# A change to a kernel

A Trainium2 kernel in Tile. Each change is traced through the code before it is run; then its result is given, and at the end why.

## The inputs

From the reference program:

~~~python
D_MODEL = 1024
BATCH = 1
SEQ = 1024
DEPTH = 2
N_MIXERS = 2
SSD_D_INNER = 2 * D_MODEL
SSD_HEAD_DIM = 64
SSD_N_HEADS = SSD_D_INNER // SSD_HEAD_DIM
SSD_N_GROUPS = 4
SSD_HEADS_PER_GROUP = SSD_N_HEADS // SSD_N_GROUPS
SSD_D_STATE = 128
SSD_D_CONV = 4
SSD_CHUNK = 128
SSD_CONV_DIM = SSD_D_INNER + 2 * SSD_N_GROUPS * SSD_D_STATE
SSD_D_IN_PROJ = SSD_D_INNER + SSD_CONV_DIM + SSD_N_HEADS
ATT_HEAD_DIM = 64
ATT_HEADS_PER_GROUP = 8
ATT_PATTERNS = ((128, 1), (512, 4), (2048, 16))
ATT_N_GROUPS = len(ATT_PATTERNS)
ATT_QKV_DIM = ATT_N_GROUPS * 3 * ATT_HEADS_PER_GROUP * ATT_HEAD_DIM
ATT_OUT_DIM = ATT_HEADS_PER_GROUP * ATT_HEAD_DIM
ROPE_THETA = 500000.0
ROPE_DIM = ATT_HEAD_DIM // 4
MOE_N_GROUPS = 4
MOE_EXPERTS_PER_GROUP = 8
MOE_N_EXPERTS = MOE_N_GROUPS * MOE_EXPERTS_PER_GROUP
MOE_TOP_K = 2
MOE_HIDDEN = 512
MOE_BLOCK = 128
DEEPNORM_ALPHA = (2 * DEPTH) ** 0.25
DEEPNORM_BETA = (8 * DEPTH) ** -0.25
LN_EPS = 1e-5
RMS_EPS = 1e-5
NEG_INF = -1e30
~~~

## The kernel

This version passes the check below. Parts that the changes do not touch are left out, as marked.

~~~python
import math
from contextlib import ExitStack
from itertools import cycle
import numpy as np
import concourse.bass as bass
import concourse.tile as tile
from concourse import mybir
from concourse.masks import make_identity
from concourse._compat import with_exitstack
F32 = mybir.dt.float32
F32R = mybir.dt.float32r
I32 = mybir.dt.int32
BF = mybir.dt.bfloat16
AF = mybir.ActivationFunctionType
ALU = mybir.AluOpType
AX = mybir.AxisListType
PSUM = bass.MemoryType.PSUM
DRAM = bass.MemoryType.DRAM
P = 128
D = 1024
T = 1024
NT = T // P
KD = D // P
NH = 32
INNER = 2048
CONVD = 3072
EPS = 1e-5
ALPHA2 = 2.0
ALPHA = ALPHA2 ** 0.5
LAG = 2
CL = "mm"
CG = "S"
AG = "sm"
LAG5 = 2
ATT_LAT = 1000
# ... lines 36 to 42 stand in the diff
SLOTS = ("jcbdg01hfei2a3", "cebdgfha01ij23")
# ... lines 44 to 50 stand in the diff
LATE = (0, 0)
XACT = (0, 1)
EXTRA = 4
HB = 3
# ... lines 55 to 62 stand in the diff
MP = (1, 3)
C_FIN = 1
C_TAIL = 1
A_FIN = 0
A_TAIL = 1
def dap(ap, off, dims):
    return bass.AP(tensor=ap.tensor, offset=ap.offset + off, ap=[list(d) for d in dims])
def token_rows(ap, run, width, per=1, base=0):
    t0, step = run
    return dap(ap, t0 * per * width + base, [[step * per * width, P], [1, width]])
def behind(tc, *insts):
    ctx = ExitStack()
    for i in insts:
        ctx.enter_context(tc.issue_after(i.ins))
    return ctx
class Pools:
    def __init__(self, rest, **names):
        self.rest, self.names = rest, names
    def tile(self, shape, dtype, name, **kw):
        return self.names.get(name, self.rest).tile(shape, dtype, name=name, **kw)
class Threads:
    def __init__(self):
        self.now, self.live = 0.0, []
    def add(self, gen, rank):
        at = sum(it[3] <= rank for it in self.live)
        self.live.insert(at, [gen, self.now, None, rank])
    def run(self):
        while self.live:
            best = None
            for it in self.live:
                if it[2] is not None and not it[2]():
# ... lines 94 to 100 left out
            assert best is not None, "every thread waits"
# ... lines 102 to 112 left out
class Common:
    def __init__(self, nc, pool):
        self.ident = pool.tile([P, P], F32, name="ident")
        make_identity(nc, self.ident)
        self.ones = pool.tile([P, P], F32, name="ones")
        nc.gpsimd.memset(self.ones, 1.0)
        self.ones_b = pool.tile([P, P], BF, name="ones_b")
        nc.gpsimd.memset(self.ones_b, 1.0)
        self.striu_b = pool.tile([P, P], BF, name="striu_b")
        nc.gpsimd.affine_select(out=self.striu_b, in_=self.ones_b, compare_op=ALU.is_gt, fill=0.0, base=0,
                                pattern=[[1, P]], channel_multiplier=-1)
        self.down = pool.tile([P, 12], F32, name="down")
        nc.gpsimd.iota(self.down[:, 0:4], pattern=[[-1, 4]], base=4, channel_multiplier=0,
                       allow_small_or_imprecise_dtypes=True)
        nc.gpsimd.iota(self.down[:, 4:12], pattern=[[-1, 8]], base=8, channel_multiplier=0,
                       allow_small_or_imprecise_dtypes=True)
        self.mhalf = pool.tile([P, 1], F32, name="mhalf")
        nc.gpsimd.memset(self.mhalf, -0.5)
        self.iotap = pool.tile([P, P], F32, name="iotap")
        nc.gpsimd.iota(self.iotap, pattern=[[1, P]], base=0, channel_multiplier=0,
                       allow_small_or_imprecise_dtypes=True)
        self.iota = self.iotap[:, 0:32]
        self.triu = pool.tile([P, P], F32, name="triu")
        nc.gpsimd.affine_select(out=self.triu, in_=self.ones, compare_op=ALU.is_ge, fill=0.0, base=0,
                                pattern=[[1, P]], channel_multiplier=-1)
def split(nc, hi, lo, src, eng=None):
    return (nc.scalar.activation(hi, src, AF.Copy),
            (eng or nc.vector).tensor_tensor(lo, src, hi.bitcast(F32), op=ALU.subtract))
def mm3(nc, out, sh, sl, mh, ml, first, last):
    nc.tensor.matmul(out, lhsT=sh, rhs=mh, start=first, stop=False)
    nc.tensor.matmul(out, lhsT=sh, rhs=ml, start=False, stop=False)
    return nc.tensor.matmul(out, lhsT=sl, rhs=mh, start=False, stop=last)
def layer_norm(nc, cm, pool, dst, src, g, b, last=False, eng=None):
    st = pool.tile([P, 2, 6], F32, name="ln_st", bufs=2)
# ... lines 147 to 157 left out
    nc.scalar.activation(src, src, AF.Identity, scale=mv[:, 3:4], bias=mv[:, 2:3])
    (eng or nc.vector).tensor_tensor(src, src, g, op=ALU.mult)
    nc.gpsimd.tensor_tensor(dst, src, b, op=ALU.add)
def ssd_phase(tc, cm, x, w_in, conv_w, conv_b, dt_bias, a_log, d_skip, norm_w, w_out, ln_g, ln_b, router):
# ... lines 162 to 166 left out
    with ctx:
        cp, lp, hp, ep, xp, fp, rp, sp = [ctx.enter_context(tc.tile_pool(name=f"a_{n}", bufs=2, reuse_waits="tile"))
                                          for n in "const late high early conv front raw scan".split()]
        sp = Pools(sp, acc=lp, yh=lp, cv_t=ep, cv_v=ep, BT=xp, CT=xp, xs=xp, Bt=fp, E=fp, zc=fp, zs=rp)
        wp = Pools(xp, xth=lp, xtl=lp, wh=hp, wr=rp)
        dr = ctx.enter_context(tc.tile_pool(name="a_dram", bufs=1, space=DRAM))
        ps = ctx.enter_context(tc.tile_pool(name="a_ps", bufs=1, reuse_waits="tile", space=PSUM))
        def pmm(shape, name="mm", bufs=3):
            return ps.tile(shape, F32, name=name, bufs=bufs)
        st = {}
        acc = {}
# ... lines 178 to 181 left out
                xt = acc[h, c] = sp.tile([P, D], F32, name="acc", bufs=4)
            st["load"] = nc.sync.dma_start(xt, x[(4 * h + c) * P:(4 * h + c + 1) * P, :])
            return xt
        def load(src):
            wr = wp.tile([P, src.shape[0] // P, src.shape[1]], F32, name="wr", bufs=3)
            nc.sync.dma_start(wr, src.rearrange("(k p) n -> p k n", p=P))
            return wr
# ... lines 189 to 197 left out
        pt = pmm([P, 512], "tr", 1)
# ... lines 199 to 203 left out
        pt = pmm([P, 512], "tr", 1)
# ... lines 205 to 295 left out
            wh = wp.tile(list(wr.shape), F32R, name="wh", bufs=2)
            wl = wp.tile(list(wr.shape), F32R, name="wl", bufs=2)
# ... lines 298 to 327 left out
            y = sp.tile([P, 512], F32, name=dst, bufs=8 if dst == "xs" else 2)
# ... lines 329 to 345 left out
                    acc[h, c] = sp.tile([P, D], F32, name="acc", bufs=4)
# ... lines 347 to 372 left out
            def raw(i):
                if i >= len(gemms):
                    return None
                u = gemms[i]
                if u[0] == "out":
                    return scaled(u[2], slice(u[3] * 256, u[3] * 256 + 256))
                c0 = 512 * u[2] + u[3] * P if u[0] == "z" else INNER + u[3] * P
                return load(w_in[:, c0:c0 + P])
# ... lines 381 to 420 left out
        def scan(h, g, lat):
# ... lines 422 to 465 left out
            def middle(c):
                cc = slice(c * P, (c + 1) * P)
                E, ecs, zc, xr, xrd = S[c]
                first = h == 0 and c == 0
# ... lines 470 to 505 left out
            def back(c):
                yh, yl, sq = S.pop(c)
                pr = pmm([P, 1], "sm", 1)
# ... lines 509 to 524 left out
        def done(h, c):
# ... lines 526 to 528 left out
            yield from st["emit"](4 * h + c, a, lambda: sp.tile([P, 4, P], F32, name="hf", bufs=2),
# ... lines 530 to 532 left out
        def last_weights():
            wh = wp.tile([P, 4, D], F32R, name="xth", bufs=1)
            wl = wp.tile([P, 4, D], F32R, name="xtl", bufs=1)
            for n in range(4):
                ns = slice(n * 256, (n + 1) * 256)
                split(nc, wh[:, :, ns], wl[:, :, ns], scaled(3, ns))
            return wh, wl
        def last(c, wh, wl):
            yield lambda: len(st["y", 1, 3]) > c and "streamed" in st
            yh, yl, rstd = st["y", 1, 3][c]
            for n in range(2):
                ns = slice(n * 512, (n + 1) * 512)
# ... lines 545 to 552 left out
        def scans():
            for h in range(2):
                for g in range(4):
                    if (h, g) == (1, 3):
                        yield lambda: ("g", 1, 3) in st
                        w = last_weights()
                        for c in range(4):
                            threads.add(last(c, *w), A_TAIL)
# ... lines 561 to 564 left out
class Router:
    def __init__(self, tc, cm, pool, keep, early, dram, layer, runs, w_rg, b_rg, w_re, b_re):
        nc = tc.nc
        self.tc, self.nc, self.cm, self.pool, self.runs, self.layer = tc, nc, cm, pool, runs, layer
        wr = early.tile([P, KD, 36], F32, name=f"rw{layer}", bufs=1)
        nc.sync.dma_start(wr[:, :, 0:4], w_rg.rearrange("(k p) n -> p k n", p=P))
        nc.sync.dma_start(wr[:, :, 4:36], w_re.rearrange("(k p) n -> p k n", p=P))
        self.w = wr
        self.seen = set()
        self.busy, self.upto = False, 0
        self.bias = early.tile([P, 36], F32, name=f"rb{layer}", bufs=1)
        nc.sync.dma_start(self.bias[:, 0:4], dap(b_rg, 0, [[0, P], [1, 4]]))
        nc.sync.dma_start(self.bias[:, 4:36], dap(b_re, 0, [[0, P], [1, 32]]))
        self.lg = early.tile([P, NT, 32], F32, name=f"lg{layer}", bufs=1)
# ... lines 579 to 584 stand in the diff
                           allow_small_or_imprecise_dtypes=True)
        self.acc = pool.tile([P, 32], F32, name=f"acc{layer}")
        self.toks = pool.tile([P, 32], I32, name=f"toks{layer}")
        self.key = pool.tile([P, 2, NT], F32, name=f"key{layer}")
        before = early.tile([P, NT, 32], BF, name=f"before{layer}", bufs=1)
        nc.gpsimd.memset(before[:, 0, :], 0.0)
        self.total = pool.tile([P, 32], BF, name=f"total{layer}")
        self.before = [before[:, i, :] for i in range(NT)] + [self.total]
    def tile(self, i, a, half, pt, pl):
# ... lines 594 to 600 stand in the diff
            for k in range(4):
                nc.tensor.transpose(p[:, k, :], a[:, (4 * q + k) * P:(4 * q + k + 1) * P], self.cm.ident)
            h = half()
            if q or i > 3:
                nc.scalar.activation(h, p, AF.Copy)
            else:
                nc.vector.tensor_copy(h, p)
            hs.append(h)
        yield 900, 1500
        lg = pl([P, 36])
        for k in range(KD):
            for t in range(0, P, 64):
                nc.tensor.matmul(lg[t:t + 64], lhsT=hs[k // 4][:, k % 4, t:t + 64], rhs=self.w[:, k, :],
                                 start=k == 0, stop=k == KD - 1)
        nc.vector.tensor_tensor(self.chosen[:, i, 0:4], lg[:, 0:4], self.bias[:, 0:4], op=ALU.add)
        nc.vector.tensor_tensor(self.lg[:, i, :], lg[:, 4:36], self.bias[:, 4:36], op=ALU.add)
        self.busy = False
        yield 1700, 6000
    def choose(self, i0, n, t):
        cm, V = self.cm, self.nc.vector
        gl, sel = self.chosen[:, i0:i0 + n, 0:4], self.chosen[:, i0:i0 + n, 4:12]
        def first(vals, mx, down, m):
            k = t(m)
            V.tensor_tensor(k, vals, mx[:, :, None].to_broadcast([P, n, m]), op=ALU.is_equal)
            V.tensor_tensor(k, k, down[:, None, :].to_broadcast([P, n, m]), op=ALU.mult)
            mk = t()
            V.tensor_reduce(mk, k, axis=AX.X, op=ALU.max)
            V.tensor_tensor(k, k, mk[:, :, None].to_broadcast([P, n, m]), op=ALU.is_equal)
            return k
        gm = t()
        V.tensor_reduce(gm, gl, axis=AX.X, op=ALU.max)
# ... lines 632 to 637 left out
        V.tensor_reduce(m1, sel, axis=AX.X, op=ALU.max)
# ... lines 639 to 642 left out
        V.tensor_reduce(m2, sel2, axis=AX.X, op=ALU.max)
        oh2 = first(sel2, m2, cm.down[:, 4:12], 8)
        A = []
# ... lines 646 to 651 left out
    def group(self, i0, n, tmp, hot, pp):
        yield lambda: self.upto == i0
        nc, cm, V = self.nc, self.cm, self.nc.vector
        cnt = [0]
        def t(*s):
            cnt[0] += 1
            if n == 1:
                return tmp.tile([P, 1, *s], F32, name=f"q{cnt[0]}", bufs=1)
            return tmp.tile([P, 4, *s], F32, name=f"r{cnt[0]}", bufs=1)[:, :n]
# ... lines 661 to 663 left out
        V.tensor_tensor(Ab, A[0], A[1], op=ALU.add)
# ... lines 665 to 679 left out
        def table(dst, R):
            pr = pp([P, 32])
# ... lines 682 to 692 left out
        self.upto = i0 + n
# ... lines 694 to 697 left out
        def b(a, m):
            return a[:, :, None].to_broadcast([P, n, m])
        ge = t(4)
        V.tensor_tensor(ge, gl, b(gm, 4), op=ALU.subtract)
        V.tensor_tensor(ee, sel, b(m1, 8), op=ALU.subtract)
# ... lines 703 to 705 left out
        V.tensor_reduce(gw, ge, axis=AX.X, op=ALU.add)
        V.reciprocal(gw, gw)
        V.tensor_reduce(es, ee, axis=AX.X, op=ALU.add)
        V.reciprocal(es, es)
        V.tensor_tensor(ee, ee, b(es, 8), op=ALU.mult)
        pw = []
        for o in oh:
            V.tensor_tensor(o, o, ee, op=ALU.mult)
            w = t()
            V.tensor_reduce(w, o, axis=AX.X, op=ALU.add)
            pw.append(w)
        sm = t()
        V.tensor_tensor(sm, pw[0], pw[1], op=ALU.add)
        V.reciprocal(sm, sm)
        V.scalar_tensor_tensor(sm, sm, 1 / ALPHA, gw, op0=ALU.mult, op1=ALU.mult)
        for k in range(2):
            gk = self.known[:, i0:i0 + n, k, 1]
            V.tensor_tensor(gk, pw[k], sm, op=ALU.mult)
            V.tensor_tensor(R[k], A[k], b(gk, 32), op=ALU.mult)
        table(self.gates, R)
        for k in range(2):
            e, ke = t(), self.key[:, k, i0:i0 + n]
# ... lines 728 to 757 stand in the diff
        return V.scalar_tensor_tensor(dst, tmp, -1.0, acc, op0=ALU.add, op1=ALU.add)
class Moe:
    def __init__(self, tc, cm, rt, layer, w_gate, w_up, w_down, ln_g, ln_b):
        self.tc, self.cm, self.rt, self.layer = tc, cm, rt, layer
        self.w_gate, self.w_up, self.w_down, self.ln_g, self.ln_b = w_gate, w_up, w_down, ln_g, ln_b
        self.scope = ExitStack()
        self.loads, self.last = [], {}
    def run(self, extra=lambda tmp: None):
        tc, cm, rt = self.tc, self.cm, self.rt
        nc = tc.nc
# ... lines 768 to 774 stand in the diff
        lp = ctx.enter_context(tc.tile_pool(name="m_l", bufs=LB, reuse_waits="tile"))
        wps = {n: ctx.enter_context(tc.tile_pool(name=f"m_w{n}", bufs=1, reuse_waits="tile")) for n in WR}
        ring = cycle(c for c in SLOTS[self.layer] if c in WR)
# ... lines 778 to 801 stand in the diff
            if cnt[0] in PLO:
# ... lines 803 to 876 stand in the diff
            return t
        def special(n):
            return kp.tile([P, 2048], F32, name=f"pre{n}")
# ... lines 880 to 886 stand in the diff
            key = sp.tile([P, 2 * NT], F32, name="ov_key", bufs=1)
            nc.vector.tensor_tensor(key, rt.key.rearrange("p k i -> p (k i)"), base[:, v].to_broadcast([P, 2 * NT]),
                                    op=ALU.subtract)
            pr = ps.tile([P, 2], F32, name="tr")
            for j in range(0, 2 * NT, 4):
                nc.vector.tensor_tensor(oc[:, j:j + 4], cm.iotap[:, None, :].to_broadcast([P, 4, P]),
                                        key[:, j:j + 4, None].to_broadcast([P, 4, P]), op=ALU.is_equal)
            for i in range(2 * NT):
                k, t = divmod(i, NT)
                for q in range(0, P, 64):
                    nc.tensor.matmul(pr[q:q + 64], lhsT=oc[:, i, q:q + 64], rhs=rt.known[:, t, k], start=i == 0,
                                     stop=i == 2 * NT - 1)
            tok = sp.tile([P, 1], I32, name=name, bufs=1)
            of = sp.tile([P, 2], F32, name=name + "f", bufs=1)
            rt.tokens(tok, pr[:, 0:1], of[:, 0:1])
            nc.vector.tensor_copy(of[:, 1:2], pr[:, 1:2])
# ... lines 903 to 959 stand in the diff
                    self.lng, self.lnb = t[:, 0:D], t[:, D:]
                    nc.sync.dma_start(self.lng, dap(self.ln_g, 0, [[0, P], [1, D]]))
                    nc.sync.dma_start(self.lnb, dap(self.ln_b, 0, [[0, P], [1, D]]))
# ... lines 963 to 994 stand in the diff
            t = self.kp.tile([P, 2, D], F32, name=f"pre{i // 2}")
            self.pairs = [t[:, 1], t[:, 0]]
        a = self.pairs.pop()
        self.tc.nc.sync.dma_start(a, token_rows(self.S, self.rt.runs[i], D))
        return a
    def combine(self, i, store):
        a = self.rows(i)
        layer_norm(self.tc.nc, self.cm, self.kp, a, a, self.lng, self.lnb, True)
        self.tc.nc.sync.dma_start(token_rows(store, self.rt.runs[i], D), a)
        return a
    def finish(self, store):
        nc = self.tc.nc
        rows = [self.rows(i) for i in range(NT)]
        for i, a in enumerate(rows):
            layer_norm(nc, self.cm, self.kp, a, a, self.lng, self.lnb, i >= NT - EL, nc.gpsimd if i in MP else None)
            nc.sync.dma_start(token_rows(store, self.rt.runs[i], D), a)
# ... lines 1011 to 1013 left out
class Rope:
    def __init__(self, tc, pool, tmp, positions):
        nc = tc.nc
        V = nc.vector
        pos = tmp[:, 0:24].bitcast(I32).rearrange("p (g j) -> p g j", g=3)
# ... lines 1019 to 1021 left out
        posf = tmp[:, 24:48]
        V.tensor_copy(posf, pos.rearrange("p g j -> p (g j)"))
        ang = tmp[:, 64:256].rearrange("p (a b) -> p a b", b=8)
# ... lines 1025 to 1027 left out
        kk = tmp[:, 256:448].rearrange("p (a b) -> p a b", b=8)
        magic = 1.5 * 2.0 ** 23
        V.tensor_scalar(kk, ang, 1.0 / TWO_PI, magic, op0=ALU.mult, op1=ALU.add)
        V.tensor_scalar(kk, kk, magic, None, op0=ALU.subtract)
# ... lines 1032 to 1052 left out
        nc.gpsimd.iota(odd, pattern=[[1, P]], base=0, channel_multiplier=1)
        V.tensor_single_scalar(odd, odd, 1, op=ALU.bitwise_and)
        V.tensor_copy(self.mask2, odd)
        V.scalar_tensor_tensor(self.mask2, self.mask2, -1e30, mask[:, P:], op0=ALU.mult, op1=ALU.min)
def attn_phase(tc, cm, rope_, xd, before, w_qkv, w_o, ln_g, ln_b, runs, emit):
    nc = tc.nc
    w_qkv, w_o = w_qkv[0], w_o[0]
    V = nc.vector
    cosb, sinb, mask, mask2 = rope_.cos, rope_.sin, rope_.mask, rope_.mask2
    ctx = ExitStack()
    with ctx:
        wp, mp, tp, xp = [ctx.enter_context(tc.tile_pool(name=f"c_{n}", bufs=2, reuse_waits="tile"))
                          for n in ("w", "m", "t", "x")]
        dr = ctx.enter_context(tc.tile_pool(name="c_dram", bufs=1, space=DRAM))
        ps = ctx.enter_context(tc.tile_pool(name="c_ps", bufs=1, reuse_waits="tile", space=PSUM))
        sp = Pools(None, xt=tp, mt=mp, **{n: wp for n in "qk u1 u2".split()}, **{n: xp for n in "xh xl kt qt".split()})
        late = {}
        def pmm(shape, name="mm", bufs=2):
            return ps.tile(shape, F32, name=name, bufs=bufs)
        def open_late():
            before.scope.close()
            cp = ctx.enter_context(tc.tile_pool(name="c_const", bufs=1, reuse_waits="tile", side="right"))
            sp.rest = ctx.enter_context(tc.tile_pool(name="c_late", bufs=2, reuse_waits="tile", side="right"))
# ... lines 1076 to 1082 left out
        def load(src):
            wr = wp.tile([P, src.shape[0] // P, src.shape[1]], F32, name="wr", bufs=2)
            nc.sync.dma_start(wr, src.rearrange("(k p) n -> p k n", p=P))
            return wr
        def weights(src):
            wr = load(src)
            wh = wp.tile(list(wr.shape), F32R, name="wh", bufs=2)
            wl = wp.tile(list(wr.shape), F32R, name="wl", bufs=2)
            split(nc, wh, wl, wr)
            return wh, wl
        KT, VT, QT, XS = {}, {}, {}, {}
        done_gemm, asked, done_att, O0, F, M, A = set(), set(), set(), {}, {}, {}, {}
        threads = Threads()
        steps = [(g, h) for g in range(3) for h in range(2)]
        def prep(g, j, xt=None):
# ... lines 1098 to 1100 left out
            xh = sp.tile([P, KD, P], F32R, name="xh", bufs=4)
            xl = sp.tile([P, KD, P], F32R, name="xl", bufs=4)
# ... lines 1103 to 1120 left out
        def flip(dst, n, r, tag):
            pt = pmm([P, 2, P], "tr", 2)
            for i in range(2):
                nc.tensor.transpose(pt[:, i, :], r[:, 2 * i:2 * i + 2, :].rearrange("p a b -> p (a b)"), cm.ident)
            V.tensor_copy(dst[:, 2 * n:2 * n + 2, :], pt)
            asked.add(tag)
# ... lines 1127 to 1175 left out
                t = wp.tile([P, 4, 512], F32, name="wr", bufs=2).rearrange("p (a b) c -> p a (b c)", a=2)
# ... lines 1177 to 1374 left out
def kernel_body(ctx, tc, x, positions, ssd_w_in, ssd_conv_w, ssd_conv_b, ssd_dt_bias, ssd_a_log, ssd_d,
# ... lines 1376 to 1380 left out
    first = ExitStack()
    rp = first.enter_context(tc.tile_pool(name="router0", bufs=1))
    dr = ctx.enter_context(tc.tile_pool(name="scratch", bufs=1, space=DRAM))
    cm = Common(nc, cp)
    x2 = dr.tile([T, D], F32, name="x2")
    runs = ([tile_run(0, i) for i in range(NT)], [tile_run(2, i) for i in range(NT)])
    rt = []
# ... lines 1388 to 1396 left out
    sp = ctx.enter_context(tc.tile_pool(name="second", bufs=1, reuse_waits="tile", side="right"))
# ... lines 1398 to 1410 left out
def kernel(**inputs):
# ... lines 1412 to 1417 left out
    for name in _INS:
        a = np.ascontiguousarray(inputs[name])
        arrays[f"in_{name}_dram"] = a
        args.append(nc.dram_tensor(f"in_{name}_dram", a.shape, _mybir.dt.from_np(a.dtype), kind="ExternalInput").ap())
    for i, (shape, dtype) in enumerate(_OUTS):
        dt = _mybir.dt.from_np(np.dtype(dtype))
        args.append(nc.dram_tensor(f"out_{i}_dram", shape, dt, kind="ExternalOutput").ap())
# ... lines 1425 to 1428 left out
~~~

## The check

Each version is built for the chip and then run in the instruction-level simulator with its race detector on. The run must end, and the outputs must be finite and agree with the reference within bounds. A version can fail by a data race, a semaphore race, a deadlock, NaN or inf, wrong values, a read of memory that it has not written, or a refusal by the build. The simulator fills memory that was never written with NaN and refuses most reads of bytes that still belong to an earlier tile. Tile gives a tile its slot at its first write; tiles of one tag take their slots in the order in which the code first writes them, while other ready work may be reordered; a deadlock over slots is found when the kernel is built.

## Change 1, to the kernel above

~~~diff
--- before.py
+++ after.py
@@ -36,7 +36,6 @@
 SCAN_LAT = 4500
 LAST_LAT = 4000
 BACK_LAT = 2000
-OVER = 12
 PRI = 300
 WR = "abcdefghij"
 LB = 2
@@ -44,7 +43,12 @@
 CAP = 112
 NS = 1
 OV = 20
-OVT = 4
+FIXED = 4
+STEPS = "SSSS" "PSSPSDSPSSSPSSSPSSSSSP"
+ONES, PAIRS = 16, 6
+HALF = 64
+MORE = 32
+PLAN = 1
 DB = 4
 XB = 1
 BETW = 1
@@ -55,8 +59,8 @@
 CUT = 1
 MPL = 4
 OBW = 4
-YB = 3
-PLD = 6
+YB = 2
+PLD = 4
 PLO = (2, 5)
 DEFER = {1: 6, 2: 2, 5: 6, 6: 2}
 EL = 2
@@ -579,6 +583,7 @@
         self.chosen = pool.tile([P, NT, 12], F32, name=f"chosen{layer}")
         self.gates = pool.tile([P, 32], F32, name=f"gates{layer}")
         self.X = dram.tile([T, D], F32, name=f"X{layer}")
+        self.S = dram.tile([T, D], F32, name=f"S{layer}")
         self.known = pool.tile([P, NT, 2, 2], F32, name=f"known{layer}")
         for i, (t0, step) in enumerate(runs):
             nc.gpsimd.iota(self.known[:, i, :, 0], pattern=[[0, 2]], base=t0 + 1, channel_multiplier=step,
@@ -594,7 +599,8 @@
         nc = self.nc
         yield lambda: not self.busy
         self.busy = True
-        (nc.scalar if self.layer in XACT else nc.sync).dma_start(token_rows(self.X, self.runs[i], D), a)
+        for dst in (self.X, self.S):
+            (nc.scalar if self.layer in XACT else nc.sync).dma_start(token_rows(dst, self.runs[i], D), a)
         hs = []
         for q in range(2):
             p = pt()
@@ -728,30 +734,85 @@
             V.tensor_tensor(f, A[k], cm.iota[:, None, :].to_broadcast([P, n, 32]), op=ALU.mult)
             V.tensor_reduce(e, f, axis=AX.X, op=ALU.add)
             V.scalar_tensor_tensor(ke, e, 1024.0, ke, op0=ALU.mult, op1=ALU.add)
-    def overflow(self, pool, tmp, pp):
+    def plan(self, pool, t, pp):
         nc, cm, V = self.nc, self.cm, self.nc.vector
-        pc = pp([32, 2])
-        nc.tensor.matmul(pc[:, 0:1], lhsT=self.total, rhs=cm.ones_b[:, 0:1], start=True, stop=True)
-        ex, gt, M = tmp[:32, 0:1], tmp[:32, 64:64 + T // CAP], tmp[:32, 128:129 + 2 * OV]
-        V.tensor_scalar(gt, cm.iota[0:32, 1:T // CAP + 1], float(CAP), None, op0=ALU.mult)
-        V.tensor_tensor(gt, gt, pc[:, 0:1].to_broadcast([32, T // CAP]), op=ALU.is_lt)
+        n, iota, eye = 32 - FIXED, cm.iota[0:32], cm.ident[0:32, 0:32]
+        at = [0]
+        def new(w):
+            at[0] += w
+            return t[:32, at[0] - w:at[0]]
+        def row(c, w):
+            return c.to_broadcast([32, w])
+        pc = pp([P, 32])
+        nc.tensor.matmul(pc, lhsT=cm.ones_b, rhs=self.total, start=True, stop=True)
+        aT = new(2 * P).rearrange("e (a p) -> e a p", a=2)
+        pa = pp([32, 2, P])
+        for k, a in enumerate((self.acc, self.gates)):
+            nc.tensor.transpose(pa[:, k, :], a, cm.ident)
+        nc.scalar.activation(aT, pa, AF.Copy)
+        d, kb = new(32), new(32)
+        cnt, num, kc, rank, far, low, cap, ex = (new(1) for _ in range(8))
+        V.tensor_tensor(d, pc[0:32], eye, op=ALU.mult)
+        V.tensor_reduce(cnt, d, axis=AX.X, op=ALU.add)
+        V.tensor_tensor(d, iota, eye, op=ALU.mult)
+        V.tensor_reduce(num, d, axis=AX.X, op=ALU.add)
+        V.scalar_tensor_tensor(kb, pc[0:32], 32.0, iota, op0=ALU.mult, op1=ALU.subtract)
+        V.scalar_tensor_tensor(kc, cnt, 32.0, num, op0=ALU.mult, op1=ALU.subtract)
+        V.tensor_tensor(d[:, :n], kb[:, FIXED:], row(kc, n), op=ALU.is_gt)
+        V.tensor_reduce(rank, d[:, :n], axis=AX.X, op=ALU.add)
+        V.tensor_scalar(far, num, float(FIXED), 100.0, op0=ALU.is_lt, op1=ALU.mult)
+        V.tensor_tensor(rank, rank, far, op=ALU.add)
+        hot = new(n)
+        V.tensor_tensor(hot, iota[:, :n], row(rank, n), op=ALU.is_equal)
+        m = new(3 * OV + n + 1)
+        V.tensor_tensor(m[:, 3 * OV + 1:], hot, row(num, n), op=ALU.mult)
+        ps = pp([P, 2, ONES + PAIRS])
+        for k in range(2):
+            nc.tensor.matmul(ps[:, k, 0:ONES], lhsT=aT[:, k, :], rhs=hot[:, 0:ONES], start=True, stop=True)
+            for z in range(2):
+                o = ONES + z * PAIRS
+                nc.tensor.matmul(ps[HALF * z:HALF * z + HALF, k, ONES:], lhsT=aT[:, k, 0:HALF],
+                                 rhs=hot[:, o:o + PAIRS], start=True, stop=True)
+        known = pool.tile([P, 2, ONES + PAIRS], F32, name="pl_known", bufs=1)
+        V.tensor_copy(known, ps)
+        toks = pool.tile([P, ONES + 2 * PAIRS], I32, name="pl_toks", bufs=1)
+        self.tokens(toks[:, :ONES + PAIRS], known[:, 0], t[:, 480:480 + ONES + PAIRS])
+        nc.gpsimd.memset(toks[0:HALF, ONES + PAIRS:], T)
+        V.tensor_copy(toks[HALF:, ONES + PAIRS:], toks[HALF:, ONES:ONES + PAIRS])
+        V.tensor_scalar(low, rank, float(ONES), None, op0=ALU.is_ge)
+        V.scalar_tensor_tensor(low, far, -0.01, low, op0=ALU.mult, op1=ALU.add)
+        V.tensor_scalar(low, low, float(HALF - CAP), float(CAP), op0=ALU.mult, op1=ALU.add)
+        V.tensor_scalar(cap, rank, 0.0, float(MORE), op0=ALU.is_equal, op1=ALU.mult)
+        V.tensor_tensor(cap, cap, low, op=ALU.add)
+        V.tensor_tensor(cnt, cnt, cap, op=ALU.subtract)
+        gt = new(T // CAP)
+        V.tensor_scalar(gt, iota[:, 0:T // CAP], float(CAP), None, op0=ALU.mult)
+        V.tensor_tensor(gt, gt, row(cnt, T // CAP), op=ALU.is_lt)
         V.tensor_reduce(ex, gt, axis=AX.X, op=ALU.add)
-        pc2 = pp([32, 2])
-        nc.tensor.matmul(pc2[:, 0:1], lhsT=cm.triu[0:32, 0:32], rhs=ex, start=True, stop=True)
-        V.tensor_tensor(M[:, 0:OV], cm.iota[0:32, 0:OV], pc2[:, 0:1].to_broadcast([32, OV]), op=ALU.is_ge)
-        V.tensor_tensor(M[:, OV:2 * OV], M[:, 0:OV], ex.to_broadcast([32, OV]), op=ALU.mult)
-        V.tensor_copy(M[:, 2 * OV:], ex)
-        pr = pp([P, 2 * OV + 1])
-        nc.tensor.matmul(pr, lhsT=cm.ones[0:32, :], rhs=M, start=True, stop=True)
-        tab = pool.tile([P, OV + 2], I32, name="ov_tab", bufs=1)
+        pe = pp([32, 2])
+        nc.tensor.matmul(pe[:, 0:1], lhsT=cm.triu[0:32, 0:32], rhs=ex, start=True, stop=True)
+        end = kc
+        V.tensor_copy(end, pe[:, 0:1])
+        V.tensor_tensor(m[:, 0:OV], iota[:, 0:OV], row(end, OV), op=ALU.is_ge)
+        V.tensor_tensor(m[:, OV:2 * OV], m[:, 0:OV], row(ex, OV), op=ALU.mult)
+        V.tensor_tensor(end, end, ex, op=ALU.subtract)
+        V.tensor_tensor(d[:, :OV], iota[:, 0:OV], row(end, OV), op=ALU.is_ge)
+        V.tensor_tensor(d[:, :OV], d[:, :OV], m[:, 0:OV], op=ALU.subtract)
+        V.tensor_tensor(m[:, 2 * OV:3 * OV], d[:, :OV], row(cap, OV), op=ALU.mult)
+        V.tensor_copy(m[:, 3 * OV:3 * OV + 1], ex)
+        pr = pp([P, 3 * OV + n + 1])
+        nc.tensor.matmul(pr, lhsT=cm.ones[0:32, :], rhs=m, start=True, stop=True)
+        tab = pool.tile([P, OV + n + 1], I32, name="pl_tab", bufs=1)
         V.tensor_scalar(tab[:, 0:OV], pr[:, 0:OV], 31.0, None, op0=ALU.min)
-        V.tensor_copy(tab[:, OV:OV + 1], pr[:, 2 * OV:])
-        V.tensor_scalar(tab[:, OV + 1:], pr[:, 2 * OV:], 1.0, 0.0, op0=ALU.subtract, op1=ALU.max)
-        base = pool.tile([P, OV], F32, name="ov_base", bufs=1)
-        V.scalar_tensor_tensor(base, pr[:, OV:2 * OV], -1.0, cm.iota[:, 1:OV + 1], op0=ALU.mult, op1=ALU.add)
-        V.tensor_scalar(base, base, float(CAP), None, op0=ALU.mult)
-        V.scalar_tensor_tensor(base, pr[:, 0:OV], 1024.0, base, op0=ALU.mult, op1=ALU.add)
-        return tab, base
+        V.tensor_copy(tab[:, OV:], pr[:, 3 * OV:])
+        base = pool.tile([P, OV + 1], F32, name="pl_base", bufs=1)
+        b = base[:, 0:OV]
+        V.scalar_tensor_tensor(b, pr[:, OV:2 * OV], -1.0, cm.iota[:, 0:OV], op0=ALU.mult, op1=ALU.add)
+        V.tensor_scalar(b, b, float(CAP), None, op0=ALU.mult)
+        V.tensor_tensor(b, b, pr[:, 2 * OV:3 * OV], op=ALU.add)
+        V.scalar_tensor_tensor(b, pr[:, 0:OV], 1024.0, b, op0=ALU.mult, op1=ALU.add)
+        V.tensor_scalar(base[:, OV:], pr[:, 3 * OV + 1:3 * OV + 2], 1024.0, float(CAP), op0=ALU.mult, op1=ALU.add)
+        return toks, known[:, 1], tab, base
     def tokens(self, dst, acc, tmp):
         V = self.nc.vector
         V.tensor_scalar(tmp, acc, 0.0, T + 1.0, op0=ALU.is_equal, op1=ALU.mult)
@@ -768,7 +829,6 @@
         w_gate, w_up, w_down = self.w_gate, self.w_up, self.w_down
         self.kp = kp = self.scope.enter_context(tc.tile_pool(name=f"m_keep{self.layer}", bufs=1, reuse_waits="tile",
                                                              side="right"))
-        dr = self.scope.enter_context(tc.tile_pool(name=f"m_dram{self.layer}", bufs=1, space=DRAM))
         ctx = ExitStack()
         sp = ctx.enter_context(tc.tile_pool(name="m_s", bufs=2, reuse_waits="tile"))
         hp = ctx.enter_context(tc.tile_pool(name="m_h", bufs=HB * CUT, reuse_waits="tile"))
@@ -778,24 +838,21 @@
         def spare():
             return wps[next(ring)].tile([P, 2048], F32, name="wr")
         ps = ctx.enter_context(tc.tile_pool(name="m_ps", bufs=2, reuse_waits="tile", space=PSUM))
-        self.S = S = dr.tile([T, D], F32, name="S")
+        S = self.S = rt.S
         G = {}
         cnt = [-1]
-        def raw(src, wr=None, **kw):
+        def raw(src, wr=None):
             wr = wr or spare()
-            if kw:
-                nc.gpsimd.memset(wr, 0.0)
             with behind(tc, *self.loads[-1:]):
-                self.loads.append(nc.sync.dma_start(wr.rearrange("p (k n) -> p k n", n=src.shape[-1]), src, **kw))
+                self.loads.append(nc.sync.dma_start(wr.rearrange("p (k n) -> p k n", n=src.shape[-1]), src))
             return wr
         def chain(eng, make, *after):
             with behind(tc, *after, *self.last.get(eng, ())):
                 i = make()
             self.last[eng] = [i]
             return i
-        def weights(src, wr, *gate):
+        def weights(wr, *gate):
             cnt[0] += 1
-            n = src.shape[-1]
             wh = hp.tile([P, 2048], F32R, name="wh")
             wl = lp.tile([P, 2048], F32R, name="wl")
             chain("act", lambda: nc.scalar.activation(wh, wr, AF.Copy))
@@ -803,74 +860,107 @@
                 nc.gpsimd.tensor_tensor(wl, wr, wh.bitcast(F32), op=ALU.subtract)
             else:
                 chain("dve", lambda: nc.vector.tensor_tensor(wl, wr, wh.bitcast(F32), op=ALU.subtract), *gate)
-            return [(wh[:, k:k + n], wl[:, k:k + n]) for k in range(0, 2048, n)]
+            return wh, wl
         def gather(g, tok):
-            return nc.gpsimd.indirect_dma_start(out=g[:CAP], out_offset=None, in_=rt.X[:, :],
-                                         in_offset=bass.IndirectOffsetOnAxis(ap=tok[:CAP], axis=0),
+            r = tok.shape[0]
+            return nc.gpsimd.indirect_dma_start(out=g[:r], out_offset=None, in_=rt.X[:, :],
+                                         in_offset=bass.IndirectOffsetOnAxis(ap=tok, axis=0),
                                          bounds_check=T - 1, oob_is_err=False)
-        def parts(wg, wu, wd):
-            up = [w.rearrange("(p k) n -> p k n", k=KD)[:, q:q + 4, :] for w in (wg, wu) for q in range(0, KD, 4)]
-            down = [wd.rearrange("(k p) n -> p k n", p=P)[:, q:q + 2, :] for q in range(0, 4, 2)]
-            return list(zip(up, [None] * len(up))), list(zip(down, [None] * len(down)))
-        def flip(src, width):
+        def parts(*ws):
+            up = [w[i].rearrange("(p k) n -> p k n", k=KD)[:, q:q + 4, :] for i in range(2) for q in (0, 4) for w in ws]
+            down = [w[2].rearrange("(k p) n -> p k n", p=P)[:, q:q + 2, :] for q in (0, 2) for w in ws]
+            return [(x, None) for x in up], [(x, None) for x in down]
+        def flip(src, width, r):
             pts = []
             for q in range(0, width, 4):
-                pts.append(ps.tile([P, 4, CAP], F32, name="tr"))
+                pts.append(ps.tile([P, 4, r], F32, name="tr"))
                 for k in range(4):
-                    make = lambda: nc.tensor.transpose(pts[-1][:, k, :], src[q + k], cm.ident[:CAP, :CAP])
+                    make = lambda: nc.tensor.transpose(pts[-1][:, k, :], src[q + k], cm.ident[:r, :r])
                     i = make() if q + k else chain("pe", make)
             self.last["pe"] = [i]
             return pts
         def parted(pts, name):
-            h, l = [sp.tile([P, 4 * len(pts), CAP], F32R, name=name + x, bufs=XB) for x in "hl"]
+            h, l = [sp.tile([P, 4 * len(pts), pts[0].shape[-1]], F32R, name=name + x, bufs=XB) for x in "hl"]
             for q, pt in enumerate(pts):
                 qs = slice(4 * q, 4 * q + 4)
                 chain("act", lambda: nc.scalar.activation(h[:, qs], pt, AF.Copy))
                 chain("dve", lambda: nc.vector.tensor_tensor(l[:, qs], pt, h[:, qs].bitcast(F32), op=ALU.subtract))
             return h, l
-        def rows_in(g):
-            g = g[:CAP].rearrange("t (p k) -> t k p", k=KD)
-            return parted(flip([g[:, k, :] for k in range(KD)], KD), "x")
-        def up(x, pieces, between=lambda: None):
-            xh, xl = x
-            pg = [ps.tile([CAP, 512], F32, name="gu") for _ in range(2)]
-            n = 0
-            for j, (src, wr) in enumerate(pieces):
-                for w in wr if isinstance(wr, list) else weights(src, wr):
-                    i, kk = divmod(n, KD)
-                    make = lambda: mm3(nc, pg[i], xh[:, kk, :], xl[:, kk, :], *w, kk == 0, kk == KD - 1)
-                    last = make() if n else chain("pe", make)
-                    n += 1
+        def whole(pts, name):
+            n = 4 * len(pts)
+            h, l = [sp.tile([P, n, CAP], F32R, name=name + x, bufs=XB).bitcast(F32).rearrange("p k t -> p (k t)") for x in "hl"]
+            to = h[:, 0:P * (n - 1)].rearrange("p (k t) -> p k t", t=P)
+            for q, pt in enumerate(pts):
+                m = min(4, n - 1 - 4 * q)
+                chain("act", lambda: nc.scalar.activation(to[:, 4 * q:4 * q + m], pt[:, 0:m], AF.Copy))
+                if m < 4:
+                    chain("dve", lambda: nc.vector.tensor_copy(l[:, 0:P], pt[:, 3]))
+            return [to[:, k] for k in range(n - 1)] + [l[:, 0:P]]
+        def sides(st, pts, name):
+            return whole(pts, name) if st.two else parted(pts, name)
+        def rows_in(st, b, tag=""):
+            r = b.tok.shape[0]
+            g = b.g[:r].rearrange("t (p k) -> t k p", k=KD)
+            return sides(st, flip([g[:, k, :] for k in range(KD)], KD, r), "x" + tag)
+        def product(out, x, k, w, n, first, last):
+            if isinstance(x, list):
+                for z in range(2):
+                    c = slice(HALF * z, HALF * z + HALF)
+                    i = nc.tensor.matmul(out[c], lhsT=x[k][:, c], rhs=w[z][:, n], start=first, stop=last)
+                return i
+            (xh, xl), (wh, wl) = x, w
+            return mm3(nc, out, xh[:, k, :], xl[:, k, :], wh[:, n], wl[:, n], first, last)
+        def pick(st, slots):
+            return [w for _, w in slots] if st.two else slots[0][1] if isinstance(slots[0][1], tuple) else weights(slots[0][1])
+        def by(st, slots):
+            n = 1 + st.two
+            return [slots[i:i + n] for i in range(0, len(slots), n)]
+        def up(st, between=lambda: None):
+            pg = [[ps.tile([b.tok.shape[0], 512], F32, name="gu", tag="acc", bufs=6) for _ in range(2)] for b in st.blocks]
+            for j, slots in enumerate(by(st, st.U)):
+                ws = pick(st, slots)
+                for q in range(4):
+                    i, kk = divmod(4 * j + q, KD)
+                    for x, p in zip(st.x, pg):
+                        make = lambda: product(p[i], x, kk, [w[:, 512 * q:512 * q + 512] for w in ws], slice(None), kk == 0,
+                                               kk == KD - 1)
+                        last = make() if j + q or p is not pg[0] else chain("pe", make)
                 if j == BETW:
                     between()
             self.last["pe"] = [last]
             return pg
-        def hidden(pg, gate):
-            h = sp.tile([P, 512], F32, name="h")[:CAP]
+        def hidden(b, pg, tag=""):
+            r = b.tok.shape[0]
+            h = sp.tile([P, 512], F32, name="h", bufs=2)[:r]
             chain("act", lambda: nc.scalar.activation(h, pg[0], AF.Silu))
-            chain("dve", lambda: nc.vector.scalar_tensor_tensor(h, h, gate[:CAP], pg[1], op0=ALU.mult, op1=ALU.mult))
+            chain("dve", lambda: nc.vector.scalar_tensor_tensor(h, h, b.gate, pg[1], op0=ALU.mult, op1=ALU.mult))
             return h
         def hidden_in(h):
-            return flip([h[:, k * P:(k + 1) * P] for k in range(4)], 4)
-        def down(h, ws):
-            hh, hl = h
-            p = [ps.tile([CAP, 512], F32, name="dn", bufs=DB) for _ in range(2)]
-            for kk, (wh, wl) in enumerate(ws):
+            return flip([h[:, k * P:(k + 1) * P] for k in range(4)], 4, h.shape[0])
+        def down(st, ws):
+            out = []
+            for b, h in zip(st.blocks, st.h):
+                p = [ps.tile([b.tok.shape[0], 512], F32, name="dn", tag="acc", bufs=6) for _ in range(2)]
+                for kk in range(4):
+                    w = [w[:, 1024 * (kk % 2):1024 * (kk % 2) + 1024] for w in ws[kk // 2]]
+                    for n in range(2):
+                        make = lambda: product(p[n], h, kk, w, slice(512 * n, 512 * n + 512), kk == 0, kk == 3)
+                        last = make() if kk + n else chain("pe", make)
+                self.last["pe"] = [last]
+                out.append(p)
+            return out
+        def rows_out(st):
+            for b, p in zip(st.blocks, st.p):
+                r = b.tok.shape[0]
+                y = sp.tile([P, D], F32, name="y", bufs=YB)
                 for n in range(2):
-                    ns = slice(512 * n, 512 * n + 512)
-                    make = lambda: mm3(nc, p[n], hh[:, kk, :], hl[:, kk, :], wh[:, ns], wl[:, ns], kk == 0, kk == 3)
-                    last = make() if kk + n else chain("pe", make)
-            self.last["pe"] = [last]
-            return p
-        def rows_out(p, tok):
-            y = sp.tile([CAP, D], F32, name="y", bufs=YB)
-            chain("act", lambda: nc.scalar.activation(y[:, 0:512], p[0], AF.Copy))
-            chain("dve", lambda: nc.vector.tensor_copy(y[:, 512:1024], p[1]))
-            nc.gpsimd.indirect_dma_start(out=S[:, :], out_offset=bass.IndirectOffsetOnAxis(ap=tok[:CAP], axis=0),
-                                         in_=y, in_offset=None, bounds_check=T - 1, oob_is_err=False,
-                                         compute_op=ALU.add)
-        def split_down(pieces):
-            return [w for piece in pieces for w in weights(*piece)]
+                    chain("act", lambda: nc.scalar.activation(y[:r, 512 * n:512 * n + 512], p[n], AF.Copy))
+                for tok in ((b.tok[:HALF], b.second) if st.two else (b.tok,)):
+                    nc.gpsimd.indirect_dma_start(
+                        out=S[:, :], out_offset=bass.IndirectOffsetOnAxis(ap=tok, axis=0), in_=y[:tok.shape[0]],
+                        in_offset=None, bounds_check=T - 1, oob_is_err=False, compute_op=ALU.add)
+        def split_down(st):
+            return [pick(st, slots) for slots in by(st, st.W)]
         def pair(i):
             t = sp.tile([P, 2048], F32, name=f"G{i}", bufs=1)
             G[i], G[i + 1] = t[:, 0:D], t[:, D:]
@@ -880,7 +970,7 @@
         for i in (0, 2):
             nc.gpsimd.memset(pair(i), 0.0)
         def load(pieces, *slots, **kw):
-            for i in slots:
+            for i in slots or [i for i in range(len(pieces)) if pieces[i][1] is None]:
                 pieces[i] = (pieces[i][0], raw(pieces[i][0], **kw))
         def place(v, oc, name="ov_tok"):
             oc = oc.rearrange("p (i t) -> p i t", t=P)
@@ -903,57 +993,85 @@
             return tok, of[:, 1:2]
         def of_expert(e):
             return [w[bass.ds(e, 1)].rearrange("o a b -> (o a) b") for w in (w_gate, w_up, w_down)]
-        U, W, xs, hs, ps_dn = {}, {}, {}, {}, {}
-        U[0], W[0] = parts(w_gate[0], w_up[0], w_down[0])
-        U[1], W[1] = parts(w_gate[1], w_up[1], w_down[1])
-        U[2], W[2] = parts(w_gate[2], w_up[2], w_down[2])
-        U[3], W[3] = parts(w_gate[3], w_up[3], w_down[3])
-        ahead = [(U[0], k) for k in range(4)] + [(p[e], k) for e in range(3) for p, e, n in ((U, e + 1, 4), (W, e, 2))
-                                                 for k in range(n)]
+        class Step:
+            def __init__(self, blocks, two=False):
+                self.blocks, self.two = blocks, two
+        class Block:
+            def __init__(self, tok, gate):
+                self.tok, self.gate = tok, gate
+        toks, known = rt.toks, rt.known_all
+        steps = [Step([Block(toks[:CAP, e:e + 1], rt.gates[:CAP, e:e + 1])]) for e in range(FIXED)]
+        for e, st in enumerate(steps):
+            st.U, st.W = parts([w[e] for w in (w_gate, w_up, w_down)])
+        ahead = [(steps[0].U, k) for k in range(4)]
+        ahead += [(p, k) for e in range(FIXED - 1) for p, n in ((steps[e + 1].U, 4), (steps[e].W, 2)) for k in range(n)]
         ahead = ahead[:len(SLOTS[self.layer])]
         slots = [spare() if n in WR else special(n) for n in SLOTS[self.layer]]
         late = len(ahead) - LATE[self.layer]
         for (p, k), slot in zip(ahead[:late], slots):
             load(p, k, wr=slot)
-        toks, known = rt.toks, rt.known_all
-        first = [gather(G[n], toks[:, n:n + 1]) for n in range(2)]
-        for i in range(0, T, T // NS):
-            with behind(tc, *first):
-                nc.gpsimd.dma_start(S[i:i + T // NS, :], rt.X[i:i + T // NS, :])
+        blocks, n_in = [], [0]
+        def gathers(upto):
+            while n_in[0] < min(upto, len(blocks)):
+                b, k = blocks[n_in[0]], n_in[0]
+                b.g = G[k % 4]
+                first.append(gather(b.g, b.tok))
+                n_in[0] += 1
+        blocks += [st.blocks[0] for st in steps]
+        first = []
+        gathers(2)
+        first = first[:2]
         for (p, k), slot in zip(ahead[late:], slots[late:]):
             with behind(tc, known):
                 nc.vector.memset(slot[:, 0:1], 0.0)
             load(p, k, wr=slot)
-        U[0][0] = (U[0][0][0], weights(*U[0][0], known))
-        order = [*range(OVER), 32, *range(OVER, 32)]
-        spots = {e: (toks[:, e:e + 1], rt.gates[:, e:e + 1]) for e in range(32)}
-        kw = {e: {} for e in range(32)}
-        for n in range(34):
-            if n == OVT:
-                tab, base = rt.overflow(sp, kp.tile([P, 2048], F32, name="pre2"), lambda s: ps.tile(s, F32, name="tr"))
-                n_over = nc.sync.value_load(tab[0:1, OV:OV + 1], min_val=0, max_val=OV)
-                e_over = nc.sync.value_load(tab[0:1, 0:1], min_val=0, max_val=31)
-                kw[32] = dict(cond=n_over > 0)
-                U[32], W[32] = parts(*of_expert(e_over))
-            if n == OVER - PLD:
-                spots[32] = place(slice(0, 1), kp.tile([P, 2048], F32, name="pre3"), "tok1")
+        steps[0].U[0] = (steps[0].U[0][0], weights(steps[0].U[0][1], known))
+        def more(plan):
+            ptoks, pgates, tab, base = plan
+            one, two = iter(range(1, ONES)), iter(range(PAIRS))
+            for kind in STEPS[FIXED:]:
+                if kind == "P":
+                    q = next(two)
+                    c = slice(ONES + q, ONES + q + 1)
+                    st = Step([Block(ptoks[:, c], pgates[:, c])], True)
+                    st.experts = ONES + q, ONES + PAIRS + q
+                    st.blocks[0].second = ptoks[:, ONES + PAIRS + q:ONES + PAIRS + q + 1]
+                else:
+                    r = next(one) if kind == "S" else 0
+                    st = Step([Block(ptoks[:CAP, r:r + 1], pgates[:CAP, r:r + 1])])
+                    st.experts = r,
+                    if kind == "D":
+                        st.blocks.append(Block(None, None))
+                steps.append(st)
+                blocks.extend(st.blocks)
+        N = len(STEPS)
+        for n in range(N + 1):
+            st = steps[n] if n < N else None
+            before = steps[n - 1] if n else None
+            if n == PLAN:
+                plan = rt.plan(sp, sp.tile([P, 512], F32, name="h", bufs=2), lambda s: ps.tile(s, F32, name="tr"))
+                tab, base = plan[2:]
+                more(plan)
+            if n == STEPS.index("D") - PLD:
+                tok, gate = place(slice(OV, OV + 1), kp.tile([P, 2048], F32, name="pre3"), "tok1")
+                d = steps[STEPS.index("D")].blocks[1]
+                d.tok, d.gate = tok[:MORE], gate[:MORE]
             if n == 0:
-                xs[0] = rows_in(G[0])
-            for k in {0: (2, 3, 4)}.get(n, (n + 4,)):
-                if k < 33:
-                    gather(G[k % 4], spots[order[k]][0])
+                steps[0].x = [rows_in(steps[0], blocks[0])]
+            if st:
+                gathers(blocks.index(st.blocks[-1]) + 5 if n >= PLAN else FIXED)
             def between():
                 if n > 1:
-                    rows_out(ps_dn.pop(n - 2), spots[order[n - 2]][0])
+                    rows_out(steps[n - 2])
                 if n:
-                    hs[n - 1] = parted(hs[n - 1], "h")
-            if n < 33:
-                e = order[n]
+                    before.h = [sides(before, h, "h" + "d" * i) for i, h in enumerate(before.h)]
+            if st:
+                if n >= FIXED:
+                    st.U, st.W = parts(*(of_expert(nc.sync.value_load(tab[0:1, OV + 1 + r:OV + 2 + r], min_val=0, max_val=31))
+                                         for r in st.experts))
                 if n:
-                    if e not in U:
-                        U[e], W[e] = parts(w_gate[e], w_up[e], w_down[e])
-                    load(U[e], *[i for i in range(4) if U[e][i][1] is None], **kw[e])
-                pg = up(xs.pop(n), U[e], between)
+                    load(st.U)
+                pg = up(st, between)
             with behind(tc, *first, *self.loads[-1:][:n > 3]):
                 if n == 6:
                     t = kp.tile([P, 2048], F32, name="pre4")
@@ -963,32 +1081,36 @@
                 if n == EXTRA:
                     extra(kp.tile([P, D], F32, name="pre2"))
             if n:
-                e = order[n - 1]
-                load(W[e], *[i for i in range(2) if W[e][i][1] is None], **kw[e])
-                ws = split_down(W[e])
-            if n < 33:
-                h = hidden(pg, spots[order[n]][1])
+                load(before.W)
+                ws = split_down(before)
+            if st:
+                h = [hidden(b, p, "d" * i) for i, (b, p) in enumerate(zip(st.blocks, pg))]
             else:
                 between()
-            if n < 32:
-                xs[n + 1] = rows_in(G[(n + 1) % 4])
+            if n + 1 < N:
+                steps[n + 1].x = [rows_in(steps[n + 1], b, "d" * i) for i, b in enumerate(steps[n + 1].blocks)]
             if n:
-                ps_dn[n - 1] = down(hs.pop(n - 1), ws)
-            if n < 33:
-                hs[n] = hidden_in(h)
-        rows_out(ps_dn.pop(32), spots[order[32]][0])
-        n_rest = nc.values_load(tab[0:1, OV + 1:OV + 2], min_val=0, max_val=OV - 1)
-        with tc.For_i(0, n_rest, 1) as v:
-            e = nc.sync.value_load(tab[0:1, bass.ds(v + 1, 1)], min_val=0, max_val=31)
-            tok, gate = place(bass.ds(v + 1, 1), spare())
-            gather(G[0], tok)
-            u, w = parts(*of_expert(e))
+                before.p = down(before, ws)
+            if st:
+                st.h = [hidden_in(x) for x in h]
+        rows_out(steps[-1])
+        n_over = nc.values_load(tab[0:1, OV:OV + 1], min_val=0, max_val=OV)
+        with tc.For_i(0, n_over, 1) as v:
+            e = nc.sync.value_load(tab[0:1, bass.ds(v, 1)], min_val=0, max_val=31)
+            tok, gate = place(bass.ds(v, 1), spare())
+            b = Block(tok[:CAP], gate[:CAP])
+            st = Step([b])
+            b.g = G[0]
+            gather(b.g, b.tok)
+            st.U, st.W = parts(of_expert(e))
             self.loads.clear()
             self.last.clear()
-            load(u, *range(4))
-            load(w, *range(2))
-            h = parted(hidden_in(hidden(up(rows_in(G[0]), u), gate)), "h")
-            rows_out(down(h, split_down(w)), tok)
+            load(st.U)
+            load(st.W)
+            st.x = [rows_in(st, b)]
+            st.h = [parted(hidden_in(hidden(b, up(st)[0])), "h")]
+            st.p = down(st, split_down(st))
+            rows_out(st)
         ctx.close()
     def rows(self, i):
         if i % 2 == 0:
~~~

### Trace

1. Hunks in order.
 - Constants: `OVER`/`OVT` go; `STEPS`, `ONES, PAIRS = 16, 6`, `HALF`, `MORE`, `PLAN` come; `YB` 3 to 2, `PLD` 6 to 4.
 - Router: new DRAM tile `self.S`; `tile` stores `a` to both X and S.
 - `overflow` becomes `plan`: ranks, token/gate columns, `tab`, `base`; five PSUM tiles of tag "tr".
 - `Moe.run`: `S = rt.S`; helpers take a Step; PSUM "gu"/"dn" merge into tag "acc", 6 bufs; pair steps use plain fp32 weights; "xd*", "hd*" tiles appear.
 - Main loop: 26 steps, gathers by block, dynamic experts; the overflow `For_i` starts at v = 0.

2. Counts. The second string of `STEPS` has 22 letters: 6 P, 1 D, 15 S. `one` yields 1..15, D takes 0, `two` yields 0..5, so `next` never runs out. Non-fixed experts are 28 = 16 + 12. `STEPS.index("D")` is 9, so `place` runs at n = 5.

3. Scratch of `plan` in `t[P,512]`. 256 (aT) + 64 (d, kb) + 8 + 28 (hot) + 89 (m) + 9 (gt) = 454, below the 480 where `tokens` gets its 22 columns. Is all of `m` written before the `pr` matmul? Columns 0:20, 20:40, 40:60, column 60 and 61:89 each have a write. No unwritten byte is read.

4. Ranking. `kb` = 32·count − e is distinct per expert, so the non-fixed ranks are 0..27 exactly once; fixed experts gain 100 and match no column of `hot`. `low`: 100 × fp32(0.01) rounds to 1, so fixed experts give 0 and cap 112; ranks 16..27 give 64; rank 0 adds 32. These equal the rows handled: S 112, D 112+32, P 64 each. `end` reuses `kc` only after `kc`'s last comparison. In `base`, `(v − earlier)·112 + cap + 1024·e` starts each overflow block where the static rows stop, and column `OV` gives rank 0 an offset of 112. Nine steps of 112 cover 960. The selection is consistent.

5. Could overflow exceed `OV` = 20? In the worst spread rank 0 reaches 145, ranks 1..15 reach 113 and ranks 16..18 reach 65, which uses 2035 of 2048 assignments and gives 19 blocks. It fits.

6. Pair tokens. `ps[HALF*z:HALF*z+HALF, k, ONES:]` uses `hot[:, 16:22]` and `hot[:, 22:28]`, so partitions 0-63 are the first expert's and 64-127 the second's; `st.experts = ONES + q, ONES + PAIRS + q` matches. A token may choose both experts, and the Trainium skill states that a repeated index inside one accumulating scatter loses an addend. `rows_out` scatters `b.tok[:HALF]`, then `b.second`, whose first 64 entries are `T`, outside `bounds_check=T - 1`. Indices are unique within each DMA, and both write S, a tile that Tile orders.

7. "tr" slots during `plan`. At n = 1 one of the two slots holds the transposes of step 0's `h`, read only by `between` later in the code. `pc` takes the other; `pa` is written while `pc` is still to be read by `d` and `kb`. Does `pa` wait for ever? Its slot can come from `pc`, whose readers `d` and `kb` do not need `pa`, or from `sides(before, h, ...)`, which needs the act/dve chains, weights loaded ahead and the first pieces of `up(1)`. None of the latter reads plan output: `U[1]` is in `ahead`, its x was built at n = 0, and its accumulators are tag "acc". That work is ready and may be moved ahead of `pa`. No cycle closes, though the code order alone would not fit; this is the tightest spot. Then `ps` follows `pc`'s reads, `pe` follows `aT`, `pr` follows `known`.

8. "acc" slots. An ordinary iteration writes up(n) 2, then down(n−1) 2. up(n) reuses down(n−3), read by `rows_out` in up(n−1). For D: up(9) writes 4 beside down(7)'s 2, total 6. down(8) takes down(7)'s slots after `rows_out(steps[7])` in up(9). up(10) takes two of up(9)'s after `hidden`; down(9) takes the other two and down(8)'s, read in up(10). up(11) takes up(10)'s. Every release precedes its reuse in code. Banks: 6 + 2 = 8, and `[P,4,128]` fp32 is exactly 2 KiB.

9. D leaves two "tr" tiles after `hidden_in`; both are read in `between` of up(10), with no `place` or `plan` at n = 10. At n = 5 the `place` needs one slot beside step 4's single tile. Closed by the two buffers.

10. Weight ring. A pair loads 8 then 4 pieces into ten one-buffer slots. Load order U(n), W(n−1), U(n+1) equals consumption order, and `parts` interleaves the two experts so each j needs two adjacent pieces. The initial 14 are U0, U1, W0, U2, also consumption order. For its slot a load waits only for a use ten ring places earlier, so the ring by itself closes no cycle. "pre3" at n = 5 follows the use of U2 at n = 2.

11. Gather buffers. n = 0 fills blocks 0..3; n = 1 reaches 6, putting blocks 4 and 5 in G[0], G[1], whose rows were transposed at n = 0. At n = 5 `gathers(10)` stops at block 9; block 10 is gathered at n = 6 after `d.tok` is set. At n = 9, last index 10 gives 15: blocks 13 and 14 reuse G[1], G[2], blocks 9 and 10 having been transposed at n = 8. G starts as zeros over all partitions, so skipped rows are finite and their gates are 0.

12. `whole` packs pieces of 128 into `[P,8,112]`: 896 = 7·128, the eighth going to `l[:, 0:P]`. For four pieces, 448 ≥ 384. The second PSUM tile copies m = 3 and then `pt[:, 3]`. All eight pieces are written before `product` reads them. In `product` the halves write partitions 0-63 and 64-127; the Trainium skill makes the written bits per quadrant, so one half's start does not clear the other's.

13. Operands and bytes. `pc` beside `eye`, and `pr` beside `cm.iota`, are one PSUM input each. The Pool work in `plan` is a memset of SBUF. Fp32 weights feed matmul as fp32, with N = 512. SBUF: one y buffer less is −4096 B; xd and hd add about 3072 B, the plan tiles some 600 B, while the old tables leave. No growth of note.

14. S in DRAM. `self.S` gets the same rows as X in `tile`; each chosen expert's scatter adds to it, as with the former copy, and `rows` reads it. Tile orders accesses to one tile. The later `first.append` only lengthens the edges to gathers already issued in the code, and it makes no cycle here.

15. Dynamic experts. `value_load(tab[0:1, OV + 1 + r:...])` reads columns 21..48 of a 49-column table, all written by `V.tensor_copy(tab[:, OV:], pr[:, 3 * OV:])`. There are 28 loads per layer on SP; how many registers live at once is the builder's matter and cannot be settled from the printed lines.

16. Weighing. No certain fault was met. The riskiest new access is `pa` while `pc` and step 0's tile hold both "tr" slots; it is closed by `d` and `kb`, which do not need `pa`, and by `before.h = [sides(...)]`, which depends on nothing in the plan. Register pressure remains as a smaller doubt. The forecast is a pass.

Verdict before the run: it passes the check (chance of passing: 73 in 100).

### Result

The version passed the check. It also gave the right result on a Trainium2 chip.

## Why change 1 passed

A near version deadlocked:

~~~text
DeadlockException: Deadlock detected!
Tile tr_10562 (needed by I-10563, InstMatmult from kernel.py::883) is waiting for a slot of tag 'tr' (without tag= or offset=, a tile's tag is its name) of pool 'm_ps' (bufs=2); all of that tag's slots are held by tr_10546, tr_10551.
Tile wr_10871 (needed by I-10872, InstDMACopy from kernel.py::849) is waiting for a slot of tag 'wr' (without tag= or offset=, a tile's tag is its name) of pool 'm_wi' (bufs=1); all of that tag's slots are held by wr_10521.
[cut]
~~~

From that version to this one (the hunks that bear on the fault; 4 others are left out):

~~~diff
--- before.py
+++ after.py
@@ -842,11 +842,8 @@
         G = {}
         cnt = [-1]
-        def raw(srcs, wr=None):
+        def raw(src, wr=None):
             wr = wr or spare()
-            w = 2048 // len(srcs)
-            for z, src in enumerate(srcs):
-                with behind(tc, *self.loads[-1:]):
-                    self.loads.append(nc.sync.dma_start(
-                        wr[:, w * z:w * z + w].rearrange("p (k n) -> p k n", n=src.shape[-1]), src))
+            with behind(tc, *self.loads[-1:]):
+                self.loads.append(nc.sync.dma_start(wr.rearrange("p (k n) -> p k n", n=src.shape[-1]), src))
             return wr
         def chain(eng, make, *after):
@@ -871,8 +868,6 @@
                                          bounds_check=T - 1, oob_is_err=False)
         def parts(*ws):
-            u, d = 4 // len(ws), 2 // len(ws)
-            up = [[w[i].rearrange("(p k) n -> p k n", k=KD)[:, q:q + u, :] for w in ws]
-                  for i in range(2) for q in range(0, KD, u)]
-            down = [[w[2].rearrange("(k p) n -> p k n", p=P)[:, q:q + d, :] for w in ws] for q in range(0, 4, d)]
+            up = [w[i].rearrange("(p k) n -> p k n", k=KD)[:, q:q + 4, :] for i in range(2) for q in (0, 4) for w in ws]
+            down = [w[2].rearrange("(k p) n -> p k n", p=P)[:, q:q + 2, :] for q in (0, 2) for w in ws]
             return [(x, None) for x in up], [(x, None) for x in down]
         def flip(src, width, r):
@@ -892,34 +887,44 @@
                 chain("dve", lambda: nc.vector.tensor_tensor(l[:, qs], pt, h[:, qs].bitcast(F32), op=ALU.subtract))
             return h, l
-        def rows_in(b, tag=""):
+        def whole(pts, name):
+            n = 4 * len(pts)
+            h, l = [sp.tile([P, n, CAP], F32R, name=name + x, bufs=XB).bitcast(F32).rearrange("p k t -> p (k t)") for x in "hl"]
+            to = h[:, 0:P * (n - 1)].rearrange("p (k t) -> p k t", t=P)
+            for q, pt in enumerate(pts):
+                m = min(4, n - 1 - 4 * q)
+                chain("act", lambda: nc.scalar.activation(to[:, 4 * q:4 * q + m], pt[:, 0:m], AF.Copy))
+                if m < 4:
+                    chain("dve", lambda: nc.vector.tensor_copy(l[:, 0:P], pt[:, 3]))
+            return [to[:, k] for k in range(n - 1)] + [l[:, 0:P]]
+        def sides(st, pts, name):
+            return whole(pts, name) if st.two else parted(pts, name)
+        def rows_in(st, b, tag=""):
             r = b.tok.shape[0]
             g = b.g[:r].rearrange("t (p k) -> t k p", k=KD)
-            return parted(flip([g[:, k, :] for k in range(KD)], KD, r), "x" + tag)
-        def product(out, sides, k, w, n, first, last):
-            i = None
-            for a, b, f, l in ((0, 0, first, False), (0, 1, False, False), (1, 0, False, last)):
-                for (c, ws) in w:
-                    i = nc.tensor.matmul(out[c], lhsT=sides[a][:, k, c], rhs=ws[b][:, n], start=f, stop=l)
-            return i
-        def rows_of(slots, wide, two):
-            for wh, wl in slots:
-                if two:
-                    for k in range(0, 1024, wide):
-                        yield [(slice(HALF * z, HALF * z + HALF), [w[:, 1024 * z + k:1024 * z + k + wide] for w in (wh, wl)])
-                               for z in range(2)]
-                else:
-                    for k in range(0, 2048, wide):
-                        yield [(slice(None), [w[:, k:k + wide] for w in (wh, wl)])]
+            return sides(st, flip([g[:, k, :] for k in range(KD)], KD, r), "x" + tag)
+        def product(out, x, k, w, n, first, last):
+            if isinstance(x, list):
+                for z in range(2):
+                    c = slice(HALF * z, HALF * z + HALF)
+                    i = nc.tensor.matmul(out[c], lhsT=x[k][:, c], rhs=w[z][:, n], start=first, stop=last)
+                return i
+            (xh, xl), (wh, wl) = x, w
+            return mm3(nc, out, xh[:, k, :], xl[:, k, :], wh[:, n], wl[:, n], first, last)
+        def pick(st, slots):
+            return [w for _, w in slots] if st.two else slots[0][1] if isinstance(slots[0][1], tuple) else weights(slots[0][1])
+        def by(st, slots):
+            n = 1 + st.two
+            return [slots[i:i + n] for i in range(0, len(slots), n)]
         def up(st, between=lambda: None):
             pg = [[ps.tile([b.tok.shape[0], 512], F32, name="gu", tag="acc", bufs=6) for _ in range(2)] for b in st.blocks]
-            n = 0
-            for j, (src, wr) in enumerate(st.U):
-                for w in rows_of([wr if isinstance(wr, tuple) else weights(wr)], 512, st.two):
-                    i, kk = divmod(n, KD)
+            for j, slots in enumerate(by(st, st.U)):
+                ws = pick(st, slots)
+                for q in range(4):
+                    i, kk = divmod(4 * j + q, KD)
                     for x, p in zip(st.x, pg):
-                        make = lambda: product(p[i], x, kk, w, slice(None), kk == 0, kk == KD - 1)
-                        last = chain("pe", make) if n == 0 and p is pg[0] else make()
-                    n += 1
-                if j == (BETW if len(st.U) == 4 else 2 * BETW + 1):
+                        make = lambda: product(p[i], x, kk, [w[:, 512 * q:512 * q + 512] for w in ws], slice(None), kk == 0,
+                                               kk == KD - 1)
+                        last = make() if j + q or p is not pg[0] else chain("pe", make)
+                if j == BETW:
                     between()
             self.last["pe"] = [last]
@@ -954,6 +960,6 @@
                         out=S[:, :], out_offset=bass.IndirectOffsetOnAxis(ap=tok, axis=0), in_=y[:tok.shape[0]],
                         in_offset=None, bounds_check=T - 1, oob_is_err=False, compute_op=ALU.add)
-        def split_down(slots):
-            return [weights(wr) for _, wr in slots]
+        def split_down(st):
+            return [pick(st, slots) for slots in by(st, st.W)]
         def pair(i):
             t = sp.tile([P, 2048], F32, name=f"G{i}", bufs=1)
@@ -1077,5 +1083,5 @@
             if n:
                 load(before.W)
-                ws = split_down(before.W)
+                ws = split_down(before)
             if st:
                 h = [hidden(b, p, "d" * i) for i, (b, p) in enumerate(zip(st.blocks, pg))]
@@ -1083,5 +1089,5 @@
                 between()
             if n + 1 < N:
-                steps[n + 1].x = [rows_in(b, "d" * i) for i, b in enumerate(steps[n + 1].blocks)]
+                steps[n + 1].x = [rows_in(steps[n + 1], b, "d" * i) for i, b in enumerate(steps[n + 1].blocks)]
             if n:
                 before.p = down(before, ws)
~~~

The weak place is n = 8: step 7 is a pair and step 9 is "D", whose two `rows_in` calls ask for four "tr" tiles of two slots before `down`.

In the near version `split_down` called `weights` on all four pieces of a pair's W, but "wl" has `LB = 2` slots. The third split waits for `down` to read the first. `down` is chained on "pe" behind every flip; the second block's flip needs "tr" slots, freed by the first block's `parted`, which is chained on "act" and "dve" behind that third split. That is a cycle.

The ids fit. Counting back from tr_10546: three ids of `hidden`, sixteen of four `weights` calls, then loads of three ids each put the third piece at wr_10521, the holder named. Counting on, tr_10551 itself, its four transposes, the two tiles of `parted` and its four instructions take eleven ids and lead to tr_10562, the second block.

Here `pick` returns `[w for _, w in slots] if st.two`: a pair takes no "wh" or "wl" slot, so nothing blocks the chains. Single steps split two pieces, which fit. The rule, slots first written in code order plus the `chain` edges, is in the check and the code.

The trace in hindsight. The forecast was right, but its reasons do not close the real risk. Step 7 took `pa` in `plan` for the tightest spot and closed it soundly. Steps 8 to 10 cover "acc", D's tiles after `hidden_in` and the "wr" ring; none counts D's four "tr" tiles in `rows_in` at n = 8, or "wl" slots against splits made before `down`. Step 1 noted that pairs use plain fp32 weights without seeing that this keeps the order free. Step 15 left the registers open; the passing build settles that they suffice.

To carry over. Where a step consumes several split weight pieces in a later call, count the splits issued before it against their slots, and follow the per-engine chains through any transposes placed between, at the step that asks for most PSUM slots.
